# A change to a kernel

A Trainium2 kernel in raw Bass. Each change is traced through the code before it is run; then its result is given, and at the end why.

## The inputs

From the reference program:

~~~python
D_MODEL = 1024
BATCH = 1
SEQ = 256
DEPTH = 2
MEM_TOKENS = 256
HEAD_DIM = 64
MIX_WIDTH = D_MODEL
MEM_HEADS = 4
MEM_WIDTH = MEM_HEADS * HEAD_DIM
MAIN_WIDTH = MIX_WIDTH - MEM_WIDTH
S5_GROUP_DIM = 16
S5_GROUPS = MAIN_WIDTH // S5_GROUP_DIM
S5_STATE = 64
S5_DT_MIN = 0.001
S5_DT_MAX = 0.1
MOBA_HEADS = MAIN_WIDTH // HEAD_DIM
MOBA_KV_HEADS = 4
MOBA_GROUP = MOBA_HEADS // MOBA_KV_HEADS
KV_WIDTH = MOBA_KV_HEADS * HEAD_DIM
MOBA_BLOCK = 256
MOBA_TOP_BLOCKS = 3
MOBA_Q_CHUNK = 16
D_FF_DENSE = 256 * ((8 * D_MODEL // 3 + 255) // 256)
N_EXPERTS = 8
TOP_K = 2
D_FF_EXPERT = 7 * D_MODEL // 2
N_A_LAYERS = DEPTH // 2
RMS_EPS = 1e-6
NEG_INF = -1e30
kernel_name = "yoco_s5_moba_mem_moe_trunk"
~~~

The reference program's inputs, by name, type and shape:

~~~text
x: float32 [1, 256, 1024]
mem: float32 [1, 256, 1024]
l0_mix_norm: float32 [1024]
l0_w_in: float32 [1024, 1024]
l0_s5_lam_re: float32 [48, 64]
l0_s5_lam_im: float32 [48, 64]
l0_s5_log_dt: float32 [48]
l0_s5_b_re: float32 [48, 64, 16]
l0_s5_b_im: float32 [48, 64, 16]
l0_s5_c_re: float32 [48, 16, 64]
l0_s5_c_im: float32 [48, 16, 64]
l0_s5_d: float32 [768]
l0_s5_w_glu: float32 [768, 768]
l0_s5_b_glu: float32 [768]
l0_mem_norm: float32 [1024]
l0_w_mem_k: float32 [1024, 256]
l0_w_mem_v: float32 [1024, 256]
l0_mem_q_gain: float32 [64]
l0_mem_k_gain: float32 [64]
l0_w_out: float32 [1024, 1024]
l0_ffn_norm: float32 [1024]
l0_ffn_w_gate: float32 [1024, 2816]
l0_ffn_w_up: float32 [1024, 2816]
l0_ffn_w_down: float32 [2816, 1024]
kv_norm: float32 [1024]
kv_w_k: float32 [1024, 256]
kv_w_v: float32 [1024, 256]
kv_k_gain: float32 [64]
l1_mix_norm: float32 [1024]
l1_w_in: float32 [1024, 1024]
l1_moba_q_gain: float32 [64]
l1_mem_norm: float32 [1024]
l1_w_mem_k: float32 [1024, 256]
l1_w_mem_v: float32 [1024, 256]
l1_mem_q_gain: float32 [64]
l1_mem_k_gain: float32 [64]
l1_w_out: float32 [1024, 1024]
l1_ffn_norm: float32 [1024]
l1_moe_router: float32 [1024, 8]
l1_moe_w_gate: float32 [8, 1024, 3584]
l1_moe_w_up: float32 [8, 1024, 3584]
l1_moe_w_down: float32 [8, 3584, 1024]
~~~

## The kernel

This version passes the check below. Parts that the changes do not touch are left out, as marked.

~~~python
import math
import numpy as np
import concourse.bass as bass
from concourse import mybir
from contextlib import ExitStack
P = 128
T = 256
TM = T // P
D = 1024
KT = D // P
HD = 64
GROUPS, GDIM, NSTATE = 48, 16, 64
MAIN = GROUPS * GDIM
PAIRS = GROUPS // 2
STEPS = 8
CHUNKS = T // STEPS
# ... lines 17 to 31 left out
def trunk(nc, w, out):
# ... lines 33 to 35 left out
    with ctx:
        ctx.enter_context(nc.allow_non_contiguous_dma(reason="short head gain vectors"))
        sems = {}
        def S(name):
            if name not in sems:
                sems[name] = ctx.enter_context(nc.semaphore(name))
            return sems[name]
# ... lines 43 to 66 left out
        HS = at(HS0, TM, D)
        HT0 = 32768
        HT = at(HT0, KT, T)
# ... lines 70 to 77 left out
        ident = take_c(P)
# ... lines 79 to 98 left out
        Bm = at(18432, 2, PAIRS, P)
# ... lines 100 to 103 left out
        Ug = at(HT0, GROUPS, CHUNKS)
        VX = at(CT0, 2, PAIRS, CHUNKS)
# ... lines 106 to 111 left out
        U5 = at(18432, GROUPS, P, rows=CHUNKS, row0=CHUNKS)
# ... lines 113 to 126 left out
        pw = tr(2, 8, P, rows=PAIRS)
        cm = tr(2, 8, P, rows=PAIRS)
# ... lines 129 to 139 left out
        HTHL = hi_lo("ht_hl", HT0, 2, KT, T)
        CTH0 = hi_lo("ct_hi", B0, KT, T)
        HTLO1 = hi_lo("ht_lo", A0, KT, T)
# ... lines 143 to 182 left out
        def cols(name, n0, n, kt=KT):
            return [(lambda s: s[:, 0:kt * n].rearrange("p (k n) -> p k n", k=kt),
                     w[name][:, n0:n0 + n].rearrange("(k p) n -> p k n", p=P))]
        def kv_pair(a, b):
            return [(lambda s: s[:, 0:2048].rearrange("p (k n) -> p k n", k=KT), w[a].rearrange("(k p) n -> p k n", p=P)),
                    (lambda s: s[:, 2048:4096].rearrange("p (k n) -> p k n", k=KT), w[b].rearrange("(k p) n -> p k n", p=P))]
# ... lines 189 to 192 left out
        stream = [("win0a", cols("l0_w_in", 0, 512)), ("win0b", cols("l0_w_in", 512, 512)),
                  ("memkv0", kv_pair("l0_w_mem_k", "l0_w_mem_v")), ("memkv1", kv_pair("l1_w_mem_k", "l1_w_mem_v")),
                  ("glua", cols("l0_s5_w_glu", 0, 512, 6)), ("glub", cols("l0_s5_w_glu", 512, 256, 6)),
                  ("wout0a", cols("l0_w_out", 0, 512)), ("wout0a_hi", []),
                  ("wout0b", cols("l0_w_out", 512, 512)), ("wout0b_hi", [])]
# ... lines 198 to 203 left out
        stream += [("kv", kv_pair("kv_w_k", "kv_w_v")),
                   ("win1a", cols("l1_w_in", 0, 512)), ("win1a_hi", []),
                   ("win1b", cols("l1_w_in", 512, 512)), ("win1b_hi", []),
                   ("wout1a", cols("l1_w_out", 0, 512)), ("wout1a_hi", []),
                   ("wout1b", cols("l1_w_out", 512, 512)), ("wout1b_hi", [])]
# ... lines 209 to 213 left out
        for n, (_, dmas) in enumerate(stream):
# ... lines 215 to 230 left out
        uses, units = [0] * 8, {}
# ... lines 232 to 247 left out
        def unit(pe, key, b, turn=None):
            n = uses[b]
            uses[b] += 1
            units[key] = (b, n)
            if turn is not None:
                pe.wait_ge(bank_free[b], turn.value(n, PER[b]))
            elif n:
                pe.wait_ge(bank_free[b], n)
            return PS[b]
        def ready(ins, key):
            ins.then_inc(bank_full[units[key][0]], 1)
        def got(eng, key, turn=None):
            b, n = units[key]
            eng.wait_ge(bank_full[b], n + 1 if turn is None else turn.value(n + 1, PER[b]))
            return PS[b]
        def free(ins, key):
            ins.then_inc(bank_free[units[key][0]], 1)
        def read_out(eng, key, turn=None):
            b, n = units[key]
            eng.wait_ge(bank_free[b], n + 1 if turn is None else turn.value(n + 1, PER[b]))
# ... lines 268 to 282 left out
        for name in NAMES:
            if name[0] in "gud" and name[1:].isdigit():
                c = int(name[1:])
                for j in range(KT * FCH[c] // PART):
# ... lines 287 to 295 left out
        item_done = {}
        def consumed(eng, n):
            if NAMES[n] in f_last:
                f_free(eng, f_last[NAMES[n]])
            else:
                b, use = item_done[NAMES[n]]
# ... lines 302 to 317 left out
        def _(pe):
            mm = nc.tensor.matmul
            st = [0]
            def item(name):
# ... lines 322 to 324 left out
                if NAMES[st[0]] == name + "_hi":
                    st[0] += 1
                pe.wait_ge(full[slot_of(n)], need[n])
                return at(slot_of(n) * SLOT, SLOT)
            def three(p, xs, ws, start, stop, **kw):
# ... lines 330 to 349 stand in the diff
                pe.wait_ge(bank_free[b], uses[b])
                for _ in range(n):
                    mm(PS[b][:, 0:P], lhsT=ident, rhs=ident, start=True, stop=True)
            pe.wait_ge(S("ident"), 1)
            for m in range(TM):
                pe.wait_ge(S(f"ld_x{m}"), 16)
            for q in range(4):
                p = unit(pe, ("xT0", q), q)
                for k in (2 * q, 2 * q + 1):
                    for m in range(TM):
                        last = transpose(p[:, (k % 2) * T + m * P:(k % 2) * T + (m + 1) * P], XS[:, m, k * P:(k + 1) * P])
                ready(last, ("xT0", q))
# ... lines 362 to 374 stand in the diff
                                  start=(k == 0), stop=(k == KT - 1))
                    ready(last, (tag, h, m))
                item_done[name] = units[(tag, h, TM - 1)]
# ... lines 378 to 383 stand in the diff
            for q in range(4):
                p = unit(pe, ("memT", q), 2 + q)
                for k in (2 * q, 2 * q + 1):
# ... lines 387 to 402 stand in the diff
                for a in range(3):
                    last = transpose(p[:, a * P:(a + 1) * P], cnat[:, ri, a])
                ready(last, ("cT", ri))
            def proj_kv(name, src, tag, banks):
                s = item(name)
                for m in range(TM):
                    p = unit(pe, (tag, m), banks[m])
                    for h in range(2):
                        for k in range(KT):
                            last = mm(p[:, h * 256:(h + 1) * 256], lhsT=src[:, k, m * P:(m + 1) * P],
                                      rhs=s[:, h * 2048 + k * 256:h * 2048 + (k + 1) * 256],
                                      start=(k == 0 and h == 0), stop=(k == KT - 1), skip_group_check=True)
                    ready(last, (tag, m))
                item_done[name] = units[(tag, TM - 1)]
            for q in range(4):
                read_out(pe, ("memT", q))
# ... lines 419 to 443 stand in the diff
                        last = mm(b[g2 * 64:(g2 + 1) * 64, c0:c0 + CHUNKS], lhsT=Bm[:, ri, j, g2 * 64:(g2 + 1) * 64],
                                  rhs=Ug[:, g2 * PAIRS + j], start=True, stop=True, skip_group_check=True)
                        if j == 15 and g2 == 1:
                            ready(last, ("V", ri))
            ready(last, ("V", 2))
# ... lines 449 to 452 left out
            for jq in range(6):
                p = unit(pe, ("K", jq), 4 + jq % 2)
# ... lines 455 to 462 left out
                ready(last, ("K", jq))
            def mem_keys(l, banks):
                pe.wait_ge(S(f"mk{l}_rows"), 1)
                for m in range(TM):
                    p = unit(pe, ("mkT", l, m), banks[m])
# ... lines 468 to 473 left out
                    ready(last, ("mkT", l, m))
            mem_keys(0, (4, 5))
            for m in range(TM):
                p = unit(pe, ("q0T", m), m)
                for h in range(4):
                    last = transpose(p[0:HD, h * P:(h + 1) * P], HS[:, m, MAIN + h * HD:MAIN + (h + 1) * HD])
                ready(last, ("q0T", m))
            def attention(tag, heads, masked, pbuf, pt_sb, banks):
                LB, PB = banks
                ng = len(heads) // 2
                def logits(n):
                    ps = [unit(pe, (tag, "L", n, a), LB[2 * (n % 2) + a]) for a in range(2)]
                    for m in range(TM):
                        for a in range(2):
                            if masked(2 * n + a):
                                o = m * T + m * P
                                mm(ps[a][:, o:o + P], lhsT=IDB[:, :], rhs=MSKB[:, :], start=(m == 0), stop=False,
                                   skip_group_check=True)
                    for m in range(TM):
                        for a in range(2):
                            _, q, k, _, _ = heads[2 * n + a]
                            nk = P * (m + 1) if masked(2 * n + a) else T
                            last = mm(ps[a][:, m * T:m * T + nk], lhsT=q[:, m * P:(m + 1) * P], rhs=k[:, 0:nk],
                                      start=(m == 0 and not masked(2 * n + a)), stop=True, skip_group_check=True)
                            if m == TM - 1:
                                ready(last, (tag, "L", n, a))
                def flip(n):
                    for a in range(2):
                        pe.wait_ge(S(tag + "_p"), 2 * n + a + 1)
                        p = unit(pe, (tag, "PT", n, a), PB[(2 * n + a) % len(PB)])
# ... lines 504 to 510 left out
                        ready(last, (tag, "PT", n, a))
                def outs(n):
                    for a in range(2):
                        read_out(pe, (tag, "PT", n, a))
                    p = unit(pe, (tag, "O", n), PB[2 * n % len(PB)])
                    for kt_ in range(TM):
                        for a in range(2):
                            m0 = P if kt_ and masked(2 * n + a) else 0
                            last = mm(p[64 * a:64 * a + 64, m0:T], lhsT=heads[2 * n + a][3][:, kt_],
                                      rhs=pt_sb[:, (n % 2) * 2 + a, kt_ * T:(kt_ + 1) * T - m0],
                                      start=(kt_ == 0), stop=(kt_ == TM - 1), skip_group_check=True)
# ... lines 522 to 530 stand in the diff
            for j in range(PAIRS):
                for g2 in range(2):
                    mm(yb[j // 4][g2 * 32:(g2 + 1) * 32, (j % 4) * P:(j % 4 + 1) * P], lhsT=Ug[:, g2 * PAIRS + j],
                       rhs=Tj[:, g2, j], start=(j % 4 == 0), stop=False, skip_group_check=True)
            pe.wait_ge(S("xbd"), 4)
            for j in range(PAIRS):
# ... lines 537 to 539 left out
                if j % 4 == 3:
                    ready(last, ("Y", j // 4))
            idle_products(6, 3)
            for n in range(6):
                read_out(pe, ("Y", n))
            for n in range(3):
                p = unit(pe, ("yT", n), 6 + n % 2)
                for k in range(STEPS):
                    last = transpose(p[:, k * 64:(k + 1) * 64], Ysb[:, k, n * P:(n + 1) * P], 64)
                ready(last, ("yT", n))
            idle_products(0, 3)
            for n in range(3):
                read_out(pe, ("yT", n))
            sa = item("glua")
            sb_ = item("glub")
            for n in range(6):
                s, n0, wn = (sa, n * P, 512) if n < 4 else (sb_, (n - 4) * P, 256)
                p = unit(pe, ("glu", n), 4 + n % 4)
# ... lines 558 to 563 stand in the diff
                    item_done["glua" if n == 3 else "glub"] = units[("glu", n)]
            fl(0)
            def state_space_and_memory(k):
                if k == 3:
                    ou(0)
                    fl(1)
                if k == 6:
                    ou(1)
                if k < 6:
# ... lines 573 to 581 stand in the diff
                    src = HS
                    pe.wait_ge(S("rows_" + tag), TM)
                for key in parts:
                    read_out(pe, key)
                for q in range(4):
                    p = unit(pe, ("T" + tag, q), q)
                    for k in (2 * q, 2 * q + 1):
                        for m in range(TM):
                            last = transpose(p[:, (k % 2) * T + m * P:(k % 2) * T + (m + 1) * P],
                                             src[:, m, k * P:(k + 1) * P])
                    ready(last, ("T" + tag, q))
            idle_products(5, 24)
            rows_to_cols("f0")
            idle_products(5, 7)
# ... lines 596 to 598 left out
            for n, (kind, c, j) in enumerate(fparts):
                nf = FCH[c] // P
                if kind == "g" and j == 0:
                    hp = [unit(pe, ("h", c, f), f) for f in range(nf)]
                if kind == "d" and j == 0:
                    pe.wait_ge(S("hid_lo"), c + 1)
                    if c == 0:
                        acc = [unit(pe, ("ffn", b), 4 + b) for b in range(4)]
                pe.wait_ge(S("f_lo"), n + 1)
                hl = FPART[:, n % NFP, 0], FPART[:, n % NFP, 1]
                if kind == "d":
                    for m in range(TM):
                        for b in range(2):
                            end = c == len(FCH) - 1 and j == nf - 1
                            last = three(acc[2 * b + m][:, :], [HIDHL[:, c % 2, x, j, m * P:(m + 1) * P] for x in range(2)],
                                         [w_[:, b * 512:(b + 1) * 512] for w_ in hl], c == 0 and j == 0, end)
                            if end:
                                ready(last, ("ffn", 2 * b + m))
                else:
                    h, kpp = "gu".index(kind), PART // FCH[c]
                    for kk_ in range(kpp):
                        k = j * kpp + kk_
                        for f in range(nf):
                            o = kk_ * FCH[c] + f * P
                            last = three(hp[f][:, h * T:(h + 1) * T], [w_[:, o:o + P] for w_ in hl],
                                         [HTHL[:, x, k] for x in range(2)], h == 0 and k == 0, k == KT - 1,
                                         skip_group_check=True)
                            if h == 1 and k == KT - 1:
                                ready(last, ("h", c, f))
                if n not in f_bank:
                    last.then_inc(S("f_used"), 1)
            rows_to_cols("kv", XS, [("ffn", b) for b in range(4)])
            pe.wait_ge(S("ct_kv_act"), 2)
            pe.wait_ge(S("ct_kv_dve"), 2)
            proj_kv("kv", CT, "kv", (4, 5))
# ... lines 634 to 640 stand in the diff
                for m in range(TM):
# ... lines 642 to 648 stand in the diff
                for b in range(2):
                    p = unit(pe, ("q1T", 2 * h + b), banks[b])
                    for i in range(2):
                        for m in range(TM):
                            c = (4 * h + 2 * b + i) * P
                            last = transpose(p[:, i * T + m * P:i * T + (m + 1) * P], HS[:, m, c:c + P])
                    ready(last, ("q1T", 2 * h + b))
            lg, fl, ou, ng = attention("a1", A1_HEADS, lambda h: h < 12, PB1, PT1, ((0, 1, 2, 3), (6, 7, 4, 5)))
            win1b(0)
# ... lines 658 to 664 left out
            win1b(1)
            for m in range(TM):
                read_out(pe, ("mkT", 1, m))
            for n in range(ng):
                fl(n)
                if n == 2:
                    for b in range(2, 4):
                        read_out(pe, ("q1T", b))
                if n + 2 < ng:
                    lg(n + 2)
# ... lines 675 to 684 stand in the diff
            for q in range(4):
                read_out(pe, ("Tf1", q))
            pe.wait_ge(S("ld_router"), 16)
            p = unit(pe, "router", 4)
            for m in range(TM):
                for k in range(KT):
                    last = mm(p[:, m * NE:(m + 1) * NE], lhsT=HT[:, k, m * P:(m + 1) * P], rhs=ROUT[:, k],
                              start=(k == 0), stop=(k == KT - 1), skip_group_check=True)
            ready(last, "router")
            idle_products(7, 25)
            pe.wait_ge(S("sel"), 1)
            pe.wait_ge(S("tri"), 3)
            p = unit(pe, "place", 5)
            for col, terms in ((0, ((TRI, 0),)), (1, ((ONES, 0), (TRI, 1))), (2, ((ONES, 0), (ONES, 1)))):
                for q, (mat, m) in enumerate(terms):
                    last = mm(p[:, col * NE:(col + 1) * NE], lhsT=mat, rhs=SEL[:, m],
                              start=(q == 0), stop=(q == len(terms) - 1), skip_group_check=True)
            ready(last, "place")
            y_base = [0, 0]
            def gather(turn, key):
                for b in range(2):
                    p = unit(pe, (key, "xg", b), 7 - b, turn)
# ... lines 707 to 712 left out
                    ready(last, (key, "xg", b))
            def scatter(turn, key, bt, n, m):
# ... lines 715 to 717 left out
                p = unit(pe, (key, "sc", n, m), 6 + m if bt is None else 7, bt)
# ... lines 719 to 721 left out
                ready(last, (key, "sc", n, m))
            def expert(turn, key):
# ... lines 724 to 726 left out
                def flip(c):
                    read_out(pe, (key, "gu", c, 1), turn)
                    p = unit(pe, (key, "aT", c), 6, turn)
                    for f in range(4):
                        last = transpose(p[:, f * CAP:(f + 1) * CAP], HID[0:CAP, f * P:(f + 1) * P], CAP)
                    ready(last, (key, "aT", c))
                for b in range(2):
                    pe.wait_ge(bank_free[6 + b], turn.value(uses[6 + b], PER[6 + b]))
                for n in range(NPT):
                    (kind, c), j = items[n // 2], n % 2
                    if kind == "d":
                        if j == 0:
                            read_out(pe, (key, "aT", c), turn)
                            if c == 0:
                                acc = [unit(pe, (key, "y", b), 4 + b, turn) for b in range(2)]
                        hl = part(n)
                        for f in (2 * j, 2 * j + 1):
                            for b in range(2):
                                o = f % 2 * D + b * 512
                                last = three(acc[b][0:CAP, :], (AT[c % 2][:, 0, f], AT[c % 2][:, 1, f]),
                                             [w_[:, o:o + 512] for w_ in hl],
                                             c == 0 and f == 0, c == NC_E - 1 and f == 3)
                                if c == NC_E - 1 and f == 3:
                                    ready(last, (key, "y", b))
                    else:
                        if j == 0:
                            p = unit(pe, (key, "gu", c, "gu".index(kind)), 2 * (c % 2) + "gu".index(kind), turn)
                        hl = part(n)
                        for a in range(4):
                            k = 4 * j + a
                            last = three(p[0:CAP, :], (XG[:, 0, k], XG[:, 1, k]),
                                         [w_[:, a * 512:(a + 1) * 512] for w_ in hl], k == 0, k == KT - 1)
                            if n == FLIP0 and a == 1:
                                flip(0)
                                p = PS[units[(key, "gu", c, 0)][0]]
                        if j == 1:
                            ready(last, (key, "gu", c, "gu".index(kind)))
# ... lines 764 to 769 left out
                    if n == GT_AT:
                        pe.wait_ge(S("pgate"), turn.count("pgate", 1))
                        p2 = unit(pe, (key, "gt"), 7, turn)
# ... lines 773 to 777 left out
                        ready(last, (key, "gt"))
# ... lines 779 to 781 left out
            idle_products(7, 7)
# ... lines 783 to 785 left out
            idle_products(5, 11)
# ... lines 787 to 803 left out
        def _(sp):
# ... lines 805 to 808 left out
            def load_static(n):
                for dst, src in stream[n][1]:
                    sp.dma_start(dst(at(slot_of(n) * SLOT, SLOT)), src).then_inc(full[slot_of(n)], 16)
            for m in range(TM):
                sp.dma_start(XS[:, m], w["x"][0, m * P:(m + 1) * P, :]).then_inc(S(f"ld_x{m}"), 16)
            def load(dst, src, sem):
                sp.dma_start(dst, src).then_inc(S(sem), 16)
            for n in range(NA):
# ... lines 817 to 832 left out
                if n == 0:
                    for ri, name in enumerate(("l0_s5_b_re", "l0_s5_b_im")):
# ... lines 835 to 859 left out
            def load_expert(e, q):
                kind, c = items[q]
                slot = at(e_slot(q) * SLOT, SLOT)
                if kind == "d":
                    src = w["l1_moe_w_down"][bass.ds(e, 1), c * 512:(c + 1) * 512, :].rearrange("e (k p) n -> p (e k) n", p=P)
                    sp.dma_start(slot.rearrange("p (k n) -> p k n", n=D), src).then_inc(full[e_slot(q)], 16)
                else:
                    src = w["l1_moe_w_gate" if kind == "g" else "l1_moe_w_up"][bass.ds(e, 1), :, c * 512:(c + 1) * 512] \
                        .rearrange("e (k p) n -> p (e k) n", p=P)
                    sp.dma_start(slot.rearrange("p (k n) -> p k n", n=512), src).then_inc(full[e_slot(q)], 16)
# ... lines 870 to 902 left out
        def _(pool):
# ... lines 904 to 910 left out
            link(g.memset(ident, 0.0))
            link(g.affine_select(out=ident, in_=ident, compare_op=ALU.not_equal, fill=1.0, base=0,
                                 pattern=[[-1, P]], channel_multiplier=1))
            g.memset(mh, -0.5).then_inc(S("ident"), 1)
            pool.wait_ge(S("ident"), 1)
            def root(tag, n, src, dst, width):
                pool.wait_ge(S("ss_" + tag), n)
                link(g.tensor_scalar(src, src, 1.0 / width, EPS, ALU.mult, ALU.add))
                g.tensor_tensor(dst, src, mh[:, 0:src.shape[-1]], ALU.pow).then_inc(S("rs_" + tag), 1)
# ... lines 920 to 922 left out
            link(g.tensor_tensor(mask16, ident[0:32, 0:GDIM], ident[0:32, GDIM:32], ALU.add))
            g.tensor_tensor(MD, Dbc, mask16.unsqueeze(1).to_broadcast([32, PAIRS, GDIM]), ALU.mult).then_inc(S("skip"), 1)
            link(g.memset(W0bd, 0.0))
            def complex_sums(dst, tag, n0, ops):
                for n in range(PAIRS // 2):
                    pool.wait_ge(S("prods"), 4 * (n0 + n + 1))
                    b = (n0 + n) % 2
                    for ri in range(2):
                        last = g.tensor_tensor(dst[:, ri, 2 * n:2 * n + 2], prod[:, b, 2 * ri].rearrange("p (j c) -> p j c", j=2),
                                               prod[:, b, 2 * ri + 1].rearrange("p (j c) -> p j c", j=2), ops[ri])
                        if ri:
                            last.then_inc(S("s5_" + tag), 1)
            complex_sums(Wt, "w", 0, (ALU.subtract, ALU.add))
            pool.wait_ge(S("s5_w"), 12)
# ... lines 937 to 944 left out
            got(pool, ("Bm", 11))
# ... lines 946 to 952 left out
            for n in range(6):
                pool.wait_ge(S("ct0"), n + 1)
                link(g.tensor_copy(CTH0[:, n], CT[:, n]))
                g.tensor_tensor(HTHL[:, 1, n], CT[:, n], CTH0[:, n].bitcast(fp), ALU.subtract).then_inc(S("ct0_lo"), 1)
            def o_halves(tag, n, dst, k):
                read_out(pool, (tag, "O", n))
                link(g.tensor_copy(dst[:, k], CT[:, k]))
                g.tensor_tensor(HTHL[:, 1, k], CT[:, k], dst[:, k].bitcast(fp), ALU.subtract).then_inc(S(tag + "_ct"), 1)
            for n in range(2):
                o_halves("m0", n, CTH0, 6 + n)
# ... lines 963 to 973 left out
            g.tensor_copy(IDB[:, :], ident).then_inc(S("mask_b"), 1)
# ... lines 975 to 979 left out
            weights_there(pool, "wout1a")
            for c in range(2):
                out_weights("wout1a", c * PART, PART).then_inc(S("wout1_lo"), 1)
            root("kvh", 1, hss[:, 0:8], hrs[:, 0:8], HD)
            for c in range(2, 4):
                out_weights("wout1a", c * PART, PART).then_inc(S("wout1_lo"), 1)
            root("q1a", 2, hss[:, 8:24], hrs[:, 8:24], HD)
            root("q1b", 2, hss[:, 24:40], hrs[:, 24:40], HD)
            weights_there(pool, "wout1b")
            for n in range(8):
                o_halves("a1", n, HTHL[:, 0], n)
                last = out_weights("wout1b", n * PART // 2, PART // 2)
# ... lines 992 to 995 left out
        def _(act):
            ac = nc.scalar.activation
            def load(dst, src, sem):
                act.dma_start(dst, src).then_inc(S(sem), 16)
# ... lines 1000 to 1006 left out
            def square(src, tag, col, ld=None):
                for m in range(TM):
                    if ld:
                        act.wait_ge(S(f"{ld}{m}"), 16)
                    ac((at(12288, TM, D) if src is MEMR else HS)[:, m], src[:, m], ACT.Square,
                       accum_out=ss[:, col + m:col + m + 1]).then_inc(S("ss_" + tag), 1)
            def scale_rows(src, tag, col, done):
                act.wait_ge(S("rs_" + tag), 1)
                for m in range(TM):
                    ac(HS[:, m], src[:, m], ACT.Copy, scale=rs[:, col + m:col + m + 1]).then_inc(S(done), 1)
# ... lines 1017 to 1026 left out
            free(ac(gT, p[:, 0:G_ROWS], ACT.Copy), "gT")
            read_out(act, "gT")
            def gains_out(key, q, outs):
                p = got(act, (key, q))
                for dst, row in outs:
                    for a in range(2):
                        k = 2 * q + a
                        last = ac(dst[:, k], p[:, a * T:(a + 1) * T], ACT.Copy, scale=gT[:, row + k:row + k + 1])
                free(last, (key, q))
            for q in range(4):
                gains_out("xT0", q, [(HT, G_MIX0)])
            square(MEMR, "mem", 0, "ld_mem")
            def kv_out(tag, col, rows, vals):
                for m in range(TM):
                    p = got(act, (tag, m))
                    ac(rows(m), p[:, 0:256], ACT.Copy, scale=rs[:, col + m:col + m + 1])
                    free(ac(vals(m), p[:, 256:512], ACT.Copy, scale=rs[:, col + m:col + m + 1]), (tag, m))
            act.wait_ge(S("rs_mem"), 1)
            act.wait_ge(S("rs_x0"), 1)
            def win0_out(h):
                for m in range(TM):
                    p = got(act, ("win0", h, m))
                    free(ac(HS[:, m, h * 512:(h + 1) * 512], p[:, :], ACT.Copy, scale=rs[:, 2 + m:3 + m]), ("win0", h, m))
            win0_out(0)
            for q in range(4):
                gains_out("memT", q, [(MT[0], G_MEM0), (MT[1], G_MEM1)])
            win0_out(1)
            for ri in range(2):
                p = got(act, ("cT", ri))
                free(ac(cT[:, ri], p[:, 0:PAIRS * GDIM], ACT.Copy, scale=1.0 if ri == 0 else -1.0), ("cT", ri))
            for s in range(0, STEPS, 2):
# ... lines 1058 to 1067 stand in the diff
            for n in range(3):
                p = got(act, ("V", n))
                dst, src = (VX[:, n, 0:16], p[:, :].rearrange("p (j c) -> p j c", c=CHUNKS)) if n < 2 else \
                    (VX[:, :, 16:24], p[:, :].rearrange("p (r j c) -> p r j c", r=2, c=CHUNKS))
                free(ac(dst, src, ACT.Copy), ("V", n))
            for jq in range(6):
                p = got(act, ("K", jq))
                free(ac(Kst[:, :, jq * 4:jq * 4 + 4], p[0:32, :].rearrange("p (a k o) -> p k a o", a=4, k=STEPS), ACT.Copy), ("K", jq))
            act.wait_ge(S("gp"), 3)
            def mem_keys_out(l):
                for m in range(TM):
                    got(act, ("mkT", l, m))
                for m in range(TM):
                    p = got(act, ("mkT", l, m))
                    if l:
                        cp = ac(kT1[:, :, m * P:(m + 1) * P], p[:, 0:2 * P].rearrange("p (h t) -> p h t", h=2), ACT.Copy,
                                scale=gp[:, 1:2])
                    else:
                        cp = ac(kT0[:, :, m * P:(m + 1) * P], p[0:HD, :].rearrange("p (h t) -> p h t", h=4), ACT.Copy,
                                scale=gp[0:HD, 0:1])
                    free(cp, ("mkT", l, m))
            mem_keys_out(0)
            for m in range(TM):
                p = got(act, ("q0T", m))
                free(ac(QT0[:, :, m * P:(m + 1) * P], p[0:HD, :].rearrange("p (h t) -> p h t", h=4), ACT.Copy), ("q0T", m))
            act.wait_ge(S("scan"), 1)
            act.wait_ge(S("xbd_zero"), 1)
            for g2 in range(2):
                ac(Xbd[g2 * 64:(g2 + 1) * 64, 1, :, g2 * 32 + 1:g2 * 32 + 32], VX[g2 * 64:(g2 + 1) * 64, 1, :, 0:31],
                   ACT.Copy).then_inc(S("xbd"), 1)
            def weights_hi(name, stage, c):
# ... lines 1099 to 1101 left out
                ac(hi_, x, ACT.Copy).then_inc(S(stage + "_hi"), 1)
            def softmax(tag, n, pbuf, masked, heads):
                for a in range(2):
# ... lines 1105 to 1111 left out
                    free(last, (tag, "L", n, a))
            def PS_OF(tag, n, a):
                return PS[units[(tag, "L", n, a)][0]]
            def pt_out(tag, n, pt, masked):
                for a in range(2):
# ... lines 1117 to 1119 left out
                    free(ac(d[:, 0:nk], p[:, 0:nk], ACT.Copy), (tag, "PT", n, a))
            kv_out("mkv1", 0, lambda m: mkrow(1, m), lambda m: vM[1][:, m])
            for n in range(1, 6, 2):
                p = got(act, ("Y", n))
                free(ac(Ysb[:, :, n * 64:(n + 1) * 64].rearrange("p k (a o) -> p k a o", a=4),
                        p[0:64, :].rearrange("p (a k o) -> p k a o", a=4, k=STEPS), ACT.Copy), ("Y", n))
            for n in range(3):
# ... lines 1127 to 1130 left out
                free(last, ("yT", n))
            for n in range(6):
# ... lines 1133 to 1138 left out
                free(ac(SIG[:, n % 2], p[:, 0:T], ACT.Sigmoid, bias=gT[:, G_BGLU + n:G_BGLU + n + 1]), ("glu", n))
                if n in (3, 4):
                    for c in range(2 * (n - 3), 2 * (n - 3) + 2):
                        weights_hi("wout0a", "wout0", c)
            for n in range(2):
                pt_out("m0", n, PT0, lambda h: False)
            for c in range(4):
                weights_hi("wout0b", "wout0", c)
# ... lines 1147 to 1157 left out
            def f_hi(n):
# ... lines 1159 to 1164 left out
                ac(FPART[:, n % NFP, 0], at(slot_of(it) * SLOT + j * PART, PART), ACT.Copy).then_inc(S("f_hi"), 1)
# ... lines 1166 to 1170 left out
            norm("f0", 0, [("wout0", h, m) for h in range(2) for m in range(TM)])
            for q in range(4):
                p = got(act, ("Tf0", q))
                for a in range(2):
                    k = 2 * q + a
                    last = ac(HTHL[:, 0, k], p[:, a * T:(a + 1) * T], ACT.Copy, scale=gT[:, G_FFN0 + k:G_FFN0 + k + 1])
                last.then_inc(S("ht_hi"), 1)
            for n in range(NFP, len(fparts) + NFP):
# ... lines 1179 to 1185 left out
                if n - NFP in f_bank and fparts[n - NFP][0] == "u":
# ... lines 1187 to 1190 left out
                    ac(HIDHL[:, c % 2, 0, 0:nf], HID0[:, 0:nf], ACT.Copy).then_inc(S("hid_hi"), 1)
            norm("kv", 2, [("ffn", b) for b in range(4)], rows=False)
            for q in (1, 3):
                p = got(act, ("Tkv", q))
                for a in range(2):
                    last = ac(CT[:, 2 * q + a], p[:, a * T:(a + 1) * T], ACT.Copy, scale=gT[:, G_KV + 2 * q + a:G_KV + 2 * q + a + 1])
                last.then_inc(S("ct_kv_act"), 1)
            for q in (1, 3, 0, 2):
# ... lines 1199 to 1201 left out
                for a in range(2):
                    k = 2 * q + a
                    last = ac(HTHL[:, 0, k], p[:, a * T:(a + 1) * T], ACT.Copy, scale=gT[:, G_MIX1 + k:G_MIX1 + k + 1])
                last.then_inc(S("ht1_hi"), 1)
            for c in range(4):
                weights_hi("win1a", "win1", c)
            act.wait_ge(S("rs_kv"), 1)
            kv_out("kv", 2, lambda m: KVR[:, m], lambda m: VKV[:, m])
            for c in range(4):
                weights_hi("win1b", "win1", c)
            def win1_out(h, m):
                p = got(act, ("win1", h, m))
                free(ac(HS[:, m, h * 512:(h + 1) * 512], p[:, :], ACT.Copy, scale=rs[:, 2 + m:3 + m]), ("win1", h, m))
# ... lines 1215 to 1239 left out
            def hi(n, q_turn):
# ... lines 1241 to 1243 left out
                ac(w_hi(n), at(e_slot(q) * SLOT + j * HALF, HALF), ACT.Copy).then_inc(S("hi"), 1)
# ... lines 1245 to 1255 left out
            def expert(turn, key):
                later = Turn(turn.i + 1, turn.start)
                for s in range(NPT):
# ... lines 1259 to 1266 left out
                    if k in FLIP_AT:
                        p = got(act, (key, "aT", FLIP_AT[k]), turn)
                        ac(AT[FLIP_AT[k] % 2][:, 0].rearrange("p f t -> p (f t)"), p[:, 0:4 * CAP], ACT.Copy).then_inc(S("hi_small"), 1)
# ... lines 1270 to 1295 left out
        def _(dve):
# ... lines 1297 to 1366 left out
            def products(bank, key, x, n0, combos, tag, between=None):
                p = got(dve, key)
                fac = p[:, 0:16 * PAIRS].rearrange("p (r n j) -> p r j n", r=2, n=8)
                for n in range(PAIRS // 2):
# ... lines 1371 to 1373 left out
                    if t >= 2:
                        dve.wait_ge(S("s5_w") if t - 2 < 12 else S("s5_ca"), t - 1 if t - 2 < 12 else t - 13)
# ... lines 1376 to 1401 left out
            def steps_and_squares():
                for s in range(1, STEPS, 2):
                    dve.wait_ge(S(f"u_step{s}"), 32)
                    v.tensor_copy(U5[:, :, s * GDIM:(s + 1) * GDIM], U4[:, s].rearrange("p (g i) -> p g i", i=GDIM)).then_inc(S("u5_dve"), 1)
# ... lines 1406 to 1464 left out
            def weights_lo(name, stage, h, c):
                dve.wait_ge(S(stage + "_hi"), 4 * h + c + 1)
                hi_, lo_, x = weight_part(name, c * PART, PART)
                tt(lo_, x, hi_.bitcast(fp), ALU.subtract).then_inc(S(stage + "_lo"), 1)
# ... lines 1469 to 1738 left out
~~~

## The check

Each version is built for the chip and then run in the instruction-level simulator with its race detector on. The run must end, and the outputs must be finite and agree with the reference within bounds. A version can fail by a data race, a semaphore race, a deadlock, NaN or inf, wrong values, a read of memory that it has not written, or a refusal by the build. The simulator fills memory that was never written with NaN and refuses most reads of bytes that still belong to an earlier tile. The race detector takes semaphore waits and drains, with what follows from them, as order. Queue order serves between TensorE's matmuls and transposes, except in the row-tile case below; on another engine it does not order a compute instruction's write after an earlier compute instruction's read, whatever the distance. It also counts as data races, when nothing orders them, two engines on one PSUM bank and 32-partition quadrant, reads included; two matmuls from different row tiles of one tiling mode into one bank and quadrant; and two Pool instructions in which different Q7 cores both read or both write the same 16 partitions, the cores being counted from each operand's start partition. A wait on an engine's compute instruction covers its earlier compute instructions. Most reads of SBUF or PSUM bytes last written under another tensor's name are refused, padding included.

## Change 1, to the kernel above

~~~diff
--- before.py
+++ after.py
@@ -330,20 +330,22 @@
                 for q, (a, b) in enumerate(((0, 0), (1, 0), (0, 1))):
                     last = mm(p, lhsT=xs[a], rhs=ws[b], start=start and q == 0, stop=stop and q == 2, **kw)
                 return last
-            def wide(name, tag, h, m, bank, xs, stage, ahead=None):
-                if m == 0:
+            def wide(name, tag, h, ms, banks, xs, stage, ahead=None):
+                if ms[0] == 0:
                     item(name)
                 ws = weight_halves(name)
-                p = unit(pe, (tag, h, m), bank)
+                ps = [unit(pe, (tag, h, m), b) for m, b in zip(ms, banks)]
                 for k in range(KT):
-                    if ahead and h == 0 and m == 0:
+                    if ahead:
                         ahead(k)
-                    if m == 0 and k % 2 == 0:
+                    if ms[0] == 0 and k % 2 == 0:
                         pe.wait_ge(S(stage + "_lo"), 4 * h + k // 2 + 1)
-                    last = three(p[:, :], [x[:, k, m * P:(m + 1) * P] for x in xs], [w_[:, k * 512:(k + 1) * 512] for w_ in ws],
-                                 k == 0, k == KT - 1)
-                ready(last, (tag, h, m))
-                item_done[name] = item_done[name + "_hi"] = units[(tag, h, m)]
+                    for m, p in zip(ms, ps):
+                        last = three(p[:, :], [x[:, k, m * P:(m + 1) * P] for x in xs],
+                                     [w_[:, k * 512:(k + 1) * 512] for w_ in ws], k == 0, k == KT - 1)
+                        if k == KT - 1:
+                            ready(last, (tag, h, m))
+                item_done[name] = item_done[name + "_hi"] = units[(tag, h, ms[-1])]
             def transpose(o, i, rows=P):
                 return nc.tensor.transpose(o, i, ident[0:rows, 0:rows])
             def idle_products(b, n):
@@ -362,13 +364,21 @@
             pe.wait_ge(S("ld_gains"), 16 * 8)
             p = unit(pe, "gT", 4)
             ready(transpose(p[:, 0:G_ROWS], grow, G_ROWS), "gT")
+            def coefficients(b, src, key):
+                pe.wait_ge(S("s5_" + key), 1)
+                p = unit(pe, "q_" + key, b)
+                for ri in range(2):
+                    for n in range(8):
+                        last = transpose(p[:, (ri * 8 + n) * PAIRS:(ri * 8 + n + 1) * PAIRS],
+                                         src[:, ri, 7 - n if key == "cm" else n], PAIRS)
+                ready(last, "q_" + key)
             def proj_half(name, src, tag, h, banks, cols=None, between=None):
                 s = item(name)
                 for m in range(TM):
-                    if between and m == 1:
-                        between()
                     p = unit(pe, (tag, h, m), banks[2 * h + m])
                     for k in range(KT):
+                        if between and m == 1 and k in between:
+                            coefficients(*between[k])
                         if cols and m == 0 and k % 2 == 0:
                             read_out(pe, (cols, k // 2))
                         last = mm(p[:, :], lhsT=src[:, k, m * P:(m + 1) * P], rhs=s[:, k * 512:(k + 1) * 512],
@@ -378,6 +388,7 @@
             def proj_rows(names, src, tag, banks):
                 for h, name in enumerate(names):
                     proj_half(name, src, tag, h, banks)
+            idle_products(5, 12)
             proj_half("win0a", HT, "win0", 0, (0, 1, 2, 3), "xT0")
             for m in range(TM):
                 pe.wait_ge(S(f"ld_mem{m}"), 16)
@@ -387,16 +398,7 @@
                     for m in range(TM):
                         last = transpose(p[:, (k % 2) * T + m * P:(k % 2) * T + (m + 1) * P], MEMR[:, m, k * P:(k + 1) * P])
                 ready(last, ("memT", q))
-            def coefficients():
-                for b, src, key in ((6, cm, "cm"), (7, pw, "pw")):
-                    pe.wait_ge(S("s5_" + key), 1)
-                    p = unit(pe, "q_" + key, b)
-                    for ri in range(2):
-                        for n in range(8):
-                            last = transpose(p[:, (ri * 8 + n) * PAIRS:(ri * 8 + n + 1) * PAIRS],
-                                             src[:, ri, 7 - n if key == "cm" else n], PAIRS)
-                    ready(last, "q_" + key)
-            proj_half("win0b", HT, "win0", 1, (0, 1, 2, 3), None, coefficients)
+            proj_half("win0b", HT, "win0", 1, (0, 1, 2, 3), None, {0: (6, cm, "cm"), 5: (7, pw, "pw")})
             pe.wait_ge(S("ld_c"), 64)
             for ri in range(2):
                 p = unit(pe, ("cT", ri), 4 + ri)
@@ -419,25 +421,27 @@
             proj_kv("memkv0", MT[0], "mkv0", (4, 5))
             pe.wait_ge(S("u5_act"), STEPS // 2)
             pe.wait_ge(S("u5_dve"), STEPS // 2)
-            for n in range(3):
-                p = unit(pe, ("Ug", n), n)
-                for a in range(16):
-                    g = n * 16 + a
-                    last = nc.tensor.transpose(p[:, a * CHUNKS:(a + 1) * CHUNKS], U5[:, g], ident[CHUNKS:2 * CHUNKS, CHUNKS:2 * CHUNKS])
-                ready(last, ("Ug", n))
-            pe.wait_ge(S("s5_w"), 12)
             for n in range(12):
+                if n % 4 == 0:
+                    p = unit(pe, ("Ug", n // 4), n // 4)
+                    for a in range(16):
+                        g = n * 4 + a
+                        last = nc.tensor.transpose(p[:, a * CHUNKS:(a + 1) * CHUNKS], U5[:, g], ident[CHUNKS:2 * CHUNKS, CHUNKS:2 * CHUNKS])
+                    ready(last, ("Ug", n // 4))
+                if n == 0:
+                    pe.wait_ge(S("s5_w"), 12)
                 ri, jq = n // 6, n % 6
                 p = unit(pe, ("Bm", n), 4 + n % 2)
                 for a in range(4):
                     last = transpose(p[:, a * P:(a + 1) * P], Wt[:, ri, jq * 4 + a])
                 ready(last, ("Bm", n))
-            for n in range(12):
-                read_out(pe, ("Bm", n))
             for n in range(3):
                 read_out(pe, ("Ug", n))
             vb = [unit(pe, ("V", n), n) for n in range(3)]
             for j in range(PAIRS):
+                if j % 4 == 0:
+                    for ri in range(2):
+                        read_out(pe, ("Bm", 6 * ri + j // 4))
                 for ri in range(2):
                     b, c0 = (vb[ri], j * CHUNKS) if j < 16 else (vb[2], (ri * 8 + j - 16) * CHUNKS)
                     for g2 in range(2):
@@ -522,9 +526,6 @@
                     ready(last, (tag, "O", n))
                 return logits, flip, outs, ng
             lg, fl, ou, ng = attention("m0", M0_HEADS, lambda h: False, PB0, PT0, ((0, 1, 2, 3), (6, 7)))
-            for m in range(TM):
-                read_out(pe, ("q0T", m))
-                read_out(pe, ("mkT", 0, m))
             proj_kv("memkv1", MT[1], "mkv1", (6, 7))
             pe.wait_ge(S("tm"), 16 * 16)
             yb = [unit(pe, ("Y", n), n) for n in range(6)]
@@ -558,6 +559,10 @@
                 for k in range(6):
                     last = mm(p[:, 0:T], lhsT=s[:, k * wn + n0:k * wn + n0 + P], rhs=GT6[:, k], start=(k == 0), stop=(k == 5))
                 ready(last, ("glu", n))
+                if n == 0:
+                    for m in range(TM):
+                        read_out(pe, ("q0T", m))
+                        read_out(pe, ("mkT", 0, m))
                 if n < 2:
                     lg(n)
                 if n == 3 or n == 5:
@@ -573,9 +578,9 @@
                     pe.wait_ge(S("ct0_lo"), k + 1)
                 else:
                     pe.wait_ge(S("m0_ct"), k - 5)
-            for h, name in enumerate(("wout0a", "wout0b")):
-                for m in range(TM):
-                    wide(name, "wout0", h, m, 2 * h + m, (CTH0, HTHL[:, 1]), "wout0", state_space_and_memory)
+            wide("wout0a", "wout0", 0, (0, 1), (0, 1), (CTH0, HTHL[:, 1]), "wout0", state_space_and_memory)
+            for m in range(TM):
+                wide("wout0b", "wout0", 1, (m,), (2 + m,), (CTH0, HTHL[:, 1]), "wout0")
             mem_keys(1, (6, 7))
             def rows_to_cols(tag, src=None, parts=()):
                 if src is None:
@@ -634,7 +639,7 @@
             for q in range(4):
                 read_out(pe, ("Tkv", q))
             for m in range(TM):
-                wide("win1a", "win1", 0, m, m, (HTHL[:, 0], HTLO1), "win1")
+                wide("win1a", "win1", 0, (m,), (m,), (HTHL[:, 0], HTLO1), "win1")
             pe.wait_ge(S("kv_rows"), 1)
             p = unit(pe, "kvT", 6)
             for i in range(2):
@@ -642,7 +647,7 @@
                     last = transpose(p[:, i * T + m * P:i * T + (m + 1) * P], KVR[:, m, i * P:(i + 1) * P])
             ready(last, "kvT")
             def win1b(m):
-                wide("win1b", "win1", 1, m, 4 + m, (HTHL[:, 0], HTLO1), "win1")
+                wide("win1b", "win1", 1, (m,), (4 + m,), (HTHL[:, 0], HTLO1), "win1")
             def q_pairs(h, banks):
                 for m in range(TM):
                     read_out(pe, ("win1", h, m))
@@ -675,10 +680,10 @@
                 if n == 0:
                     q_pairs(1, (4, 5))
                 ou(n)
-            for h, name in enumerate(("wout1a", "wout1b")):
-                for m in range(TM):
-                    wide(name, "wout1", h, m, 2 * h + m, (HTHL[:, 0], HTHL[:, 1]), "wout1",
-                         lambda k: pe.wait_ge(S("a1_ct"), k + 1))
+            wide("wout1a", "wout1", 0, (0, 1), (0, 1), (HTHL[:, 0], HTHL[:, 1]), "wout1",
+                 lambda k: pe.wait_ge(S("a1_ct"), k + 1))
+            for m in range(TM):
+                wide("wout1b", "wout1", 1, (m,), (2 + m,), (HTHL[:, 0], HTHL[:, 1]), "wout1")
             idle_products(7, 6)
             rows_to_cols("f1", XS, [("wout1", h, m) for h in range(2) for m in range(TM)])
             idle_products(7, 7)
@@ -1058,10 +1063,10 @@
                 act.wait_ge(S(f"u_step{s}"), 32)
                 ac(U5[:, :, s * GDIM:(s + 1) * GDIM], U4[:, s].rearrange("p (g i) -> p g i", i=GDIM), ACT.Copy).then_inc(S("u5_act"), 1)
             kv_out("mkv0", 0, lambda m: mkrow(0, m), lambda m: vM[0][:, m])
-            for n in range(3):
-                p = got(act, ("Ug", n))
-                free(ac(Ug[:, n * 16:(n + 1) * 16], p[:, :].rearrange("p (a c) -> p a c", a=16), ACT.Copy), ("Ug", n))
             for n in range(12):
+                if n % 4 == 0:
+                    p = got(act, ("Ug", n // 4))
+                    free(ac(Ug[:, n * 4:n * 4 + 16], p[:, :].rearrange("p (a c) -> p a c", a=16), ACT.Copy), ("Ug", n // 4))
                 p = got(act, ("Bm", n))
                 ri, jq = n // 6, n % 6
                 free(ac(Bm[:, ri, jq * 4:jq * 4 + 4], p[:, :].rearrange("p (a c) -> p a c", a=4), ACT.Copy), ("Bm", n))
~~~

### Trace

1. The diff, hunk by hunk.
- `wide` takes lists `ms` and `banks`. One call may hold two open groups, and `ahead` runs whenever it is given.
- `coefficients` moves above `proj_half`. `between` becomes a dict from k to one call (banks 6 and 7).
- `idle_products(5, 12)` is added before win0a.
- Ug (banks 0..2) and Bm (banks 4, 5) transposes interleave on PE, and the twelve Bm read-outs move into the V loop.
- The q0T and mkT0 read-outs move from before memkv1 to after glu 0.
- The wout0a and wout1a calls become paired (banks 0, 1). The win1a, win1b, wout0b and wout1b calls are only respelled.
- On ACT, the Ug copies are interleaved with the Bm copies.

2. `wide`, flags and counts. In the paired call each bank gets its own three products per k. `start` is set only at k == 0, q == 0, and `stop` only at k == 7, q == 2. The PSUM rules on `first_mm` in the Trainium skill limit the clearing to one bank's quadrants, so bank 1's start leaves bank 0 alone. `ready` fires once per m at k == 7. `item(name)` still runs once per name, through `ms[0] == 0`. The `_lo` waits run 1..4 for h = 0 and 5..8 for h = 1, as before; the m = 1 calls follow them on PE. `item_done` ends at the m = 1 unit. `ahead` reaches only h = 0. The counts hold.

3. Does claiming bank 1 early make a cycle in wout0? The unit waits for the previous holder of bank 1 to be freed. The m0 logits n = 0 used banks 0 and 1, freed by ACT's softmax (`free(last, (tag, "L", n, a))`). `fl(0)` precedes this wide. Inside the open groups, `ou(0)`, `fl(1)` and `ou(1)` use banks 6 and 7, as `((0, 1, 2, 3), (6, 7))` shows, so they neither touch banks 0 and 1 nor wait for this result. The act side consumes the rows only in `norm("f0", ...)`, which asks for all four units. No cycle appears.

4. The same question for wout1. Logits n = 6 were the last attention use of banks 0 and 1, and n = 7 used 2 and 3. `fl(n)` waits `a1_p` up to 16 before wide starts, so softmax 6 is past. `a1_ct` comes from Pool's `o_halves`, which needs the O units, all issued before. Bank 1's release does not depend on an `a1_ct` consumer, so nothing waits in a ring.

5. `coefficients`. For win0b, m = 1: at k = 0 the unit of bank 3 exists, then cm goes to bank 6; at k = 5 pw goes to bank 7; bank 3's accumulation continues. The transposes write other banks, so bank 3's bits stay. `p` and `last` inside the helper are local. Could `s5_pw` need win0b's result or q_cm? Both waits used to stand before any of the m = 1 products and `s5_pw` before them too, so the passing program produced `s5_pw` without win0b's m = 1 result. As for q_cm: cm was already readied before pw's wait, so a dependence on q_cm would be met as before; k = 0 still precedes k = 5. Could something that waits q_cm overwrite pw's source? q_cm's increment preceded the pw transposes in the old order too, so it never gave that cover. A later wait on win0 (1, 1) still covers both. Closed.

6. `idle_products(5, 12)`. It waits `bank_free[5]` for `uses[5]`, which is 0, hence met at once; xT0 used banks 0..3 and gT bank 4. `ident` is covered by PE's `pe.wait_ge(S("ident"), 1)`. The next holder, memT q = 3, is also a TensorE write with 128 rows, so queue order serves, and no other engine has touched bank 5. The function is defined above the call.

7. Bm shares memory with U5: `Bm = at(18432, 2, PAIRS, P)` and `U5 = at(18432, GROUPS, P, ...)` start at the same element and each span 6144 elements (U5 on partitions 32..63). Formerly all U5 reads preceded every Bm copy. Does an early Bm copy now destroy unread U5?
- Bm n writes elements from ri·3072 + jq·512, which is 512·n, length 512: U5 groups 4n..4n+3.
- n = 0: groups 0..15 are transposed first, then Bm 0; ACT writes groups 0..3.
- n = 3: ACT writes groups 12..15, all read in block 0.
- n = 4: PE reads groups 16..31 before the Bm 4 product; ACT writes 16..19 only after `got(act, ("Bm", 4))`.
- n = 11: ACT writes 44..47; block 2 (32..47) was read at n = 8.
The Bm increment covers the earlier PE instructions, so write after read is ordered. A later U5 read touches only groups not yet overwritten. U5 writes by ACT and DVE are ordered through `u5_act` and `u5_dve` on PE.

8. Indices and progress there. `g = n * 4 + a` gives 0..15, 16..31, 32..47; ACT's `Ug[:, n * 4:n * 4 + 16]` matches. ACT takes Ug 0, Bm 0..3, Ug 1, and so on, in PE's order. Bm n waits for Bm n−2's free on its bank, already due on ACT. The `s5_w` wait comes after Ug 0, still before Bm 0. No stall. Ug uses row tile 32 in banks 0..2 and Bm writes banks 4 and 5, so no shared bank arises between row tiles.

9. V loop. At j = 0 PE waits Bm 0 and Bm 6, at j = 12 Bm 3 and 9, at j = 20 Bm 5 and 11. `lhsT=Bm[:, ri, j, ...]` needs copy 6·ri + j//4, exactly what is waited. All Ug are read out before the loop. ACT reaches V only after the Bm copies and those do not need V. The loop is covered.

10. Removed waits before memkv1: q0T (banks 0, 1) and mkT0 (banks 4, 5). The Y units take banks 0..5, and `unit` waits `bank_free` for their earlier uses, so the PSUM reuse stays guarded. The m0 logits, first readers of QT0 and kT0, come after the moved read-outs at glu n = 0; lg(1) follows. memkv1 reads MT[1], covered by the memT read-outs before memkv0. Does ACT's mkv1 copy lose an order? The ACT reads no longer covered are PSUM and `gp`; the address of `mkrow(1, m)` is in omitted lines, so an alias cannot be excluded there, yet nothing printed suggests one. Y's ACT copies follow `xbd` at 4, which PE waits, so they keep cover over earlier ACT work.

11. Weighing. No certain fault was found. The riskiest new access is ACT's Bm copy over U5 while later groups are unread; it is closed by `got(act, ("Bm", n))` with group 4n..4n+3 inside block n//4. The remaining doubt lies in omitted addresses behind the removed waits. The forecast is that the version passes.

Verdict before the run: it passes the check (chance of passing: 85 in 100).

### Result

The version passed the check. It also gave the right result on a Trainium2 chip.

## Why change 1 passed

A near version failed with a data race:

~~~text
RaceCondition: Single-core race (core 0)
WRITE(ring_49) without proper synchronization with prior op READ(ring_49) which is PE instruction #94, but this WRITE is only synchronized with PE instructions through #93. The current op is SDMA packets on HWDGE queue of SP (qSPDynamicHW) engines 0,1,2,3,4,5,6,7,8,9,10,11,12,13,14,15 (#37 on engine 0).
Prior Instruction I-189 :  PE Matmult wait:S[s5_pw]>=1 out=[dt.float32@bank7_set:[[512, 128], [1, 24]]] in=[dt.float32@work_50_set+23552:[[24528, 24], [1, 24]], dt.float32@ring_49_set+20228:[[28672, 24], [1, 128]]] start_tensor_calc=True stop_tensor_calc=True is_transpose=True tile_size=(32, 128) tile_position=(0, 0) 
[cut]
~~~

From that version to this one:

~~~diff
--- before.py
+++ after.py
@@ -365,11 +365,19 @@
             p = unit(pe, "gT", 4)
             ready(transpose(p[:, 0:G_ROWS], grow, G_ROWS), "gT")
+            def coefficients(b, src, key):
+                pe.wait_ge(S("s5_" + key), 1)
+                p = unit(pe, "q_" + key, b)
+                for ri in range(2):
+                    for n in range(8):
+                        last = transpose(p[:, (ri * 8 + n) * PAIRS:(ri * 8 + n + 1) * PAIRS],
+                                         src[:, ri, 7 - n if key == "cm" else n], PAIRS)
+                ready(last, "q_" + key)
             def proj_half(name, src, tag, h, banks, cols=None, between=None):
                 s = item(name)
                 for m in range(TM):
-                    if between and m == 1:
-                        between()
                     p = unit(pe, (tag, h, m), banks[2 * h + m])
                     for k in range(KT):
+                        if between and m == 1 and k in between:
+                            coefficients(*between[k])
                         if cols and m == 0 and k % 2 == 0:
                             read_out(pe, (cols, k // 2))
@@ -391,14 +399,5 @@
                         last = transpose(p[:, (k % 2) * T + m * P:(k % 2) * T + (m + 1) * P], MEMR[:, m, k * P:(k + 1) * P])
                 ready(last, ("memT", q))
-            def coefficients(b, src, key):
-                pe.wait_ge(S("s5_" + key), 1)
-                p = unit(pe, "q_" + key, b)
-                for ri in range(2):
-                    for n in range(8):
-                        last = transpose(p[:, (ri * 8 + n) * PAIRS:(ri * 8 + n + 1) * PAIRS],
-                                         src[:, ri, 7 - n if key == "cm" else n], PAIRS)
-                ready(last, "q_" + key)
-            proj_half("win0b", HT, "win0", 1, (0, 1, 2, 3), None, lambda: coefficients(6, cm, "cm"))
-            coefficients(7, pw, "pw")
+            proj_half("win0b", HT, "win0", 1, (0, 1, 2, 3), None, {0: (6, cm, "cm"), 5: (7, pw, "pw")})
             pe.wait_ge(S("ld_c"), 64)
             for ri in range(2):
~~~

The easiest place to break was the read of `pw`. The near version ran `coefficients(7, pw, "pw")` after the whole win0b projection. Its message names PE #94, I-189, a transpose waiting `s5_pw` into bank7 that reads ring_49. An SP DMA that rewrites ring_49 was synchronized only through PE #93. #93 is win0b's last matmul by count: 12 idle products, 16 xT0 transposes, one for gT, 16 win0a matmuls, 16 memT transposes, then 8 win0b matmuls, 16 cm transposes and 8 win0b matmuls make 93. The `ready(last, (tag, h, m))` on it signals win0b's m = 1 unit. Which DMA writes is not printed, nor whether it is held by that unit through `consumed` or through ACT's read-out of win0.

Here `{0: (6, cm, "cm"), 5: (7, pw, "pw")}` issues those transposes at k = 5 of m = 1, before the k = 7 matmul and its `ready(last, (tag, h, m))`. A wait on that unit therefore covers them. The deciding rule is the check's: "A wait on an engine's compute instruction covers its earlier compute instructions", and none after it. The Trainium skill agrees that MATMULs complete in program order.

The U5 overlap holds too: Bm n covers groups 4n to 4n+3, transposed before it.

The trace in hindsight. Step 5 decided it: "A later wait on win0 (1, 1) still covers both" is the protection that the near version lacked, though the step named neither the ring memory nor the SP DMA that rewrites it. Step 11 ranked the Bm copy over U5 as riskiest; its account is sound, but the near failure lay at `pw`. Step 3 leaned on the cut bodies of `softmax` and `norm`, step 5 on a waiter not printed, and step 10 on the unseen address of `mkrow`. The pass settles those doubts for the check, and the chip gave the right result.

To carry over. When a transpose or matmul that reads ring memory is moved around a projection, check that it is issued before the instruction whose completion releases that memory to the refilling DMA.
